# A change to a kernel

A Trainium2 kernel in raw Bass. Each change is traced through the code before it is run; then its result is given, and at the end why.

## The inputs

From the reference program:

~~~python
D_MODEL = 1024
BATCH = 1
SEQ = 256
DEPTH = 2
N_MIXERS = 2
N_A = (DEPTH + 1) // 2
N_B = DEPTH // 2
SSM_EXPAND = 2
D_INNER = SSM_EXPAND * D_MODEL
SSM_HEAD_DIM = 64
SSM_HEADS = D_INNER // SSM_HEAD_DIM
SSM_GROUPS = 8
SSM_HPG = SSM_HEADS // SSM_GROUPS
SSM_STATE = 128
CONV_K = 4
CONV_DIM = D_INNER + 2 * SSM_GROUPS * SSM_STATE
SSM_IN_DIM = D_INNER + CONV_DIM + SSM_HEADS
NORM_GROUP = D_INNER // SSM_GROUPS
CHUNK = 128
DT_MIN = 0.001
DT_MAX = 0.1
MLA_HEADS = 16
Q_LORA = 384
KV_LORA = 256
QK_NOPE = 64
QK_ROPE = 32
V_DIM = 64
QK_DIM = QK_NOPE + QK_ROPE
MLA_IN_DIM = Q_LORA + KV_LORA + QK_ROPE
ROPE_THETA = 10000.0
Q_BLOCK = 128
D_FF = 2816
EPS = 1e-6
DEPTH_2 = 1
CHUNK_2 = 64
MLSTM_HEADS = 4
MLSTM_HD = D_MODEL // MLSTM_HEADS
MLSTM_W = MLSTM_HEADS * MLSTM_HD
DIFF_HEADS = 8
DIFF_HD = D_MODEL // (2 * DIFF_HEADS)
DIFF_W = DIFF_HEADS * 2 * DIFF_HD
RET_HEADS = 4
RET_HD = D_MODEL // RET_HEADS
RET_W = RET_HEADS * RET_HD
N_IN = sum(IN_SIZES)
def setup_inputs(seed=0):
    out = dict(first_inputs(seed))
    for name, value in second_inputs(seed + 1).items():
        if name != "x":
            out[name + "_2"] = value
    return out
def setup_inputs(seed=0):
    import zlib
    import numpy as np
    out = dict(_drawn_inputs(seed))
    spreads = {}
    factors = {'mla_q_a_norm': 6.337,
     'mla_q_norm': 6.525,
     'mla_k_norm': 6.452,
     'diff_lambda_2': 5.429,
     'diff_subln_2': 2.903}
    for name, (base, spread) in spreads.items():
        noise = np.random.default_rng([zlib.crc32(name.encode()), seed]).standard_normal(out[name].shape)
        drawn = base * np.exp(spread * noise) if base else spread * noise
        out[name] = __import__('jax').numpy.asarray(drawn.astype(out[name].dtype))
    for name, factor in factors.items():
        out[name] = (out[name] * factor).astype(out[name].dtype)
    return out
~~~

## The kernel

This version passes the check below. Parts that the changes do not touch are left out, as marked.

~~~python
import math
from contextlib import ExitStack
import numpy as np
import concourse.bass as bass
from concourse import mybir
FP32 = mybir.dt.float32
FP32R = mybir.dt.float32r
I32 = mybir.dt.int32
ALU = mybir.AluOpType
ACT = mybir.ActivationFunctionType
AX = mybir.AxisListType
P = 128
# ... lines 13 to 27 left out
MH, QL, KVL, DN, DR, DV = 16, 384, 256, 64, 32, 64
DQ = DN + DR
HR = DR // 2
# ... lines 31 to 67 left out
def build(nc, x, positions, norm_w, ffn_w_gate, ffn_w_up, ffn_w_down, ssm_w_in, ssm_conv_w,
# ... lines 69 to 73 left out
    with ctx:
# ... lines 75 to 96 left out
            return Block(BLK, [(lambda t, h=h: t[:, h * DM:(h + 1) * DM].rearrange("p (k n) -> p k n", k=1),
                                v[:, bass.ds(2 * j + h, 1), :]) for h in range(2)])
        def natural_blocks(w, c0, chunks, width=512):
            n0 = len(blocks)
            for c in range(chunks):
                for h in range(2):
                    blocks.append(rows_block(w, 4 * h, 4, c0 + c * width, width))
            return n0
        def feature_blocks(w, c0, pairs):
            n0 = len(blocks)
            for c in range(pairs):
                blocks.append(rows_block(w, 0, KD, c0 + c * 2 * P, 2 * P))
            return n0
        def out_blocks(w, ks):
            n0 = len(blocks)
            for c in range(ks // 2):
                blocks.append(rows_block(w, 2 * c, 2, 0, DM))
            return n0
        FFN_W = [(ffn_w_gate[0, 0], ffn_w_up[0, 0], ffn_w_down[0, 0]),
                 (ffn_w_gate[0, 1], ffn_w_up[0, 1], ffn_w_down[0, 1]),
                 (ffn_w_gate[1, 0], ffn_w_up[1, 0], ffn_w_down[1, 0]),
                 (ffn_w_gate[1, 1], ffn_w_up[1, 1], ffn_w_down[1, 1]),
                 (w_ffn_in_2[0], w_ffn_in_2[0], w_ffn_out_2[0])]
        N = {}
        def ffn_add(i):
            wg, wu, wd = FFN_W[i]
            N[f"ffn{i}"] = ffn_blocks(wg, wu, FF if i == 4 else 0, wd)
        ffn_add(0)
        win = ssm_w_in[0]
        N["z"] = natural_blocks(win, 0, 1)
        N["bc0"] = feature_blocks(win, 2 * D_INNER, 1)
        N["dt"] = len(blocks)
        blocks.append(rows_block(win, 0, KD, D_INNER + XBC, SSM_HEADS))
        N["bc"] = feature_blocks(win, 2 * D_INNER + 2 * P, 7) - 1
        N["xs"] = feature_blocks(win, D_INNER, 8)
        N["z_rest"] = natural_blocks(win, 512, 3) - 2
        N["ssm_out"] = out_blocks(ssm_w_out[0], D_INNER // P)
        ffn_add(1)
        ffn_add(2)
# ... lines 136 to 142 stand in the diff
                          rows_block(mla_w_kv_b[0], 0, 2, g * 4 * (DN + DV), 4 * (DN + DV)))
        N["mla_out"] = out_blocks(mla_w_out[0], KD)
        ffn_add(3)
        N["mv"] = natural_blocks(in2, C_MV, 1)
        N["mqk0"] = feature_blocks(in2, C_MQ, 1)
        N["if"] = len(blocks)
        blocks.append(rows_block(in2, 0, KD, C_MI, 2 * LH))
        N["mqk"] = feature_blocks(in2, C_MQ + 2 * P, 7) - 1
        N["mv_rest"] = natural_blocks(in2, C_MV + 512, 1)
        N["mo"] = natural_blocks(in2, C_MO, 2)
        N["gm"] = natural_blocks(in2, C_G, 2)
        N["mlstm_out"] = out_blocks(w_mlstm_out_2[0], KD)
        N["dqk"] = feature_blocks(in2, C_DQ, 8)
        N["dv"] = natural_blocks(in2, C_DV, 2)
        N["gd"] = natural_blocks(in2, C_G + DM, 1)
        N["rv"] = natural_blocks(in2, C_RV, 1)
        natural_blocks(in2, C_G + DM + 512, 1)
        natural_blocks(in2, C_RV + 512, 1)
        N["diff_out"] = out_blocks(w_diff_out_2[0], KD)
        N["rqk"] = feature_blocks(in2, C_RQ, 8)
        N["rg"] = natural_blocks(in2, C_RG, 2)
        N["gr"] = natural_blocks(in2, C_G + 2 * DM, 2)
        N["ret_out"] = out_blocks(w_ret_out_2[0], KD)
        N["y_out"] = out_blocks(w_out_2[0], KD)
        ffn_add(4)
        NB = len(blocks)
        raw = [sb(f"raw{s}", [P, BLK], align=LINE) for s in range(SLOTS)]
        whi = [sb(f"whi{s}", [P, BLK], FP32R, align=LINE) for s in range(SLOTS)]
        wlo = [sb(f"wlo{s}", [P, BLK], FP32R, align=LINE) for s in range(SLOTS)]
        raw_loaded = [sem(f"raw_loaded{s}") for s in range(SLOTS)]
        hi_done, lo_done, block_used = sem("hi_done"), sem("lo_done"), sem("block_used")
        xs_ = sb("x_sb", [P, NT, DM])
        xn = sb("xn", [P, NT, DM])
        XT = sb("XT", [P, KD, 2, SEQ], FP32R, align=LINE)
        aT = sb("aT", [P, 2, 2 * SEQ], FP32R, align=LINE)
        aTh, aTl = aT[:, 0, :], aT[:, 1, :]
        XTh, XTl = XT[:, :, 0, :], XT[:, :, 1, :]
        ident = sb("ident", [P, P])
        causal = sb("causal", [P, TRI])
# ... lines 182 to 198 left out
        PS = ctx.enter_context(nc.psum_tensor("PS", [P, 8, 512], FP32))
# ... lines 200 to 277 left out
        def mul_out_part(pe, n, lefts, t, k, first, last, bank=lambda t, c: psD[:, 2 * t + c, :], halves=(0, 1)):
# ... lines 279 to 283 left out
        def mul_out(pe, n, it, lefts, first, last, bank=lambda t, c: psD[:, 2 * t + c, :], by_half=None):
# ... lines 285 to 322 left out
        def mul_features(pe, n, bank, it=0):
# ... lines 324 to 481 left out
        def ffn_act(act, i, at, norm):
# ... lines 483 to 491 left out
            hi_upto(act, at, n0 + 2)
# ... lines 493 to 512 left out
            hi_upto(act, at, at.n + 1)
        def ffn_dve(dve, i, at, norm):
# ... lines 515 to 536 left out
            lo_upto(dve, at, n0 + 1)
            dve.wait_ge(S_N["row_done"], ROWS_OF_RSTD[norm])
            gate_sum(0, UP, n0 + 1)
            lo_upto(dve, at, n0 + 2)
# ... lines 541 to 556 left out
            lo_upto(dve, at, at.n)
        def hi_upto(act, at, n):
            while at.n <= min(n, NB - 1):
                split_hi(act, at.n)
                at.n += 1
        def lo_upto(dve, at, n):
            while at.n <= min(n, NB - 1):
                split_lo(dve, at.n)
                at.n += 1
# ... lines 566 to 654 left out
        def norm_dve(dve, i, col, add, at=None, upto=None, Xh=XTh, Xl=XTl):
# ... lines 656 to 659 left out
            if upto is not None:
                lo_upto(dve, at, upto)
# ... lines 662 to 699 left out
        def left_act(act, S, Xh, base=0):
# ... lines 701 to 704 left out
        def left_dve(dve, S, Xh, Xl, base=0):
# ... lines 706 to 709 left out
        def project_pe(pe, S, n, Xh, Xl, base=0, by_tile=None, by_half=None):
# ... lines 711 to 724 left out
        qn_row = sb("qn_row", [P, DQ])
        kn_row = sb("kn_row", [P, DQ])
        q_gain = sb("q_gain", [DQ, 1])
        k_gain = sb("k_gain", [DN, 1])
# ... lines 729 to 731 left out
        krot = sb("krot", [P, NT, DR])
# ... lines 733 to 921 left out
        def ssm_act(act, at):
            nd, nx, nz, no = N["dt"], N["bc"], N["z_rest"], N["ssm_out"]
            row_act(act, 1, PS[:, 2, 0:SEQ])
            hi_upto(act, at, N["bc0"])
            scaled_act(act, 1)
            hi_upto(act, at, nd)
# ... lines 928 to 931 left out
            hi_upto(act, at, nd + 2)
            act.wait_ge(A["in"], 48)
            act.activation(expa[:, :], alog[:, :], ACT.Exp).then_inc(A["e"], 1)
            for i in range(NXB + 1):
                hi_upto(act, at, nx + i + 2)
# ... lines 937 to 965 left out
            for g in range(-1, SSM_G):
# ... lines 967 to 981 left out
                hi_upto(act, at, nz + Z_AHEAD[g + 1])
# ... lines 983 to 989 left out
            for g in range(1, SSM_G):
                hi_upto(act, at, no + g + 1)
                high(g)
            hi_upto(act, at, no + 9)
# ... lines 994 to 997 left out
        def ssm_dve(dve, at, own):
# ... lines 999 to 1001 left out
            lo_upto(dve, at, nd + 2)
# ... lines 1003 to 1029 left out
            for i in range(NXB):
                lo_upto(dve, at, nx + i + 2)
# ... lines 1032 to 1056 left out
            for g in range(-1, SSM_G):
# ... lines 1058 to 1076 left out
                lo_upto(dve, at, nz + Z_AHEAD[g + 1])
# ... lines 1078 to 1085 left out
            for g in range(1, SSM_G):
                lo_upto(dve, at, no + g + 1)
                low(g)
            lo_upto(dve, at, no + 8)
# ... lines 1090 to 1130 left out
        q_nat = sb("q_nat", [P, 2, NT, 4, DQ], where=mla_ctx)
        k_nat = sb("k_nat", [P, 2, NT, 4, DQ], where=mla_ctx)
        v_nat = sb("v_nat", [P, NT, MH, DV], where=mla_ctx)
        qT = sb("qT", [DQ, MH, SEQ], where=mla_ctx)
        kT = sb("kT", [DQ, MH, SEQ], where=mla_ctx)
        hss, hvar, hrs = (sb(n, [P, 4, 3, NT, 4], where=mla_ctx) for n in "head_sums head_var head_rs".split())
# ... lines 1137 to 1147 left out
        M = sems("mla", "in gain1 trig_in trig_out mask sq var r cn ct ch cl qcopied sqq sqk vcopied qv kv qr kr rot roped qn qp krr kb kn "
                        "turned tc s nm e pt ptc o od lt lh ll")
        RW = KVL + DR
        def mla_tables_pool(pool, own):
            for i in range(HR):
                m = pool.memset(freq[:, i:i + 1], float(np.float32(1.0) / np.float32(ROPE_THETA) ** np.float32(2 * i / DR)))
# ... lines 1154 to 1161 left out
        def mla_tables_dve(dve, own):
            dve.wait_ge(M["in"], 80)
            own.link(dve.tensor_tensor(q_gain[0:DN, :], q_gain[0:DN, :], k_gain[:, :], ALU.mult))
# ... lines 1165 to 1188 left out
        FILLS = {1: ("q", 1, 0, 5), 2: ("k", 1, 0, 5), 3: ("q", 1, 1, 5), 4: ("k", 1, 1, 5),
                 5: ("q", 2, 0, 5), 6: ("q", 2, 1, 5), 7: ("k", 2, 0, 5), 8: ("k", 2, 1, 5),
                 9: ("q", 3, 0, 5), 10: ("q", 3, 1, 5), 11: ("k", 3, 0, 5), 13: ("k", 3, 1, 5)}
        FILL_ORDER = FIRST_FILLS + [FILLS[h] for h in sorted(FILLS)]
        OUT_TURN = {7: 0, 11: 1, 14: 2}
        OUT_BANK = [3, 5, 5, 5]
        def fill_count(kind, g, half):
            return [f[:3] for f in FILL_ORDER].index((kind, g, half)) + 1
        def q_of(g):
            return q_nat[:, g % 2, :, :, :]
        def k_of(g):
            return k_nat[:, g % 2, :, :, :]
        def kv_out(g):
            return KV_BANKS[g].rearrange("p t (h e) -> p t h e", e=DN + DV)
        def each(r, width):
            return r.unsqueeze(3).to_broadcast([P, NT, 4, width])
        def mla_pe(pe):
            nq, nk = N["cq"], N["kvr"]
            G = [psG[:, t, 0:QL] for t in range(NT)]
            mul_first_rows(pe, nq, 4, G, QL, XTh, XTl, None)
            H = [PS[:, 6 + t, 0:RW] for t in range(NT)]
            def turn_c(k_tiles):
                for c in k_tiles:
                    for t in range(NT):
                        o = C_AT[c] * SEQ + t * P
                        m = pe.transpose(flatD[:, o:o + P], cn[:, t, c * P:(c + 1) * P], ident[:, :])
                    m.then_inc(M["ct"], 1)
            def q_part(g, part):
                mul_rows(pe, N[f"q{g}"], 0, 0, 3, 4 * DQ, [Q_BANKS[g][:, t, 0:4 * DQ] for t in range(NT)], True, True,
                         Xh=cTh, Xl=cTl, ready=lambda k: (M["cl"], k + 1), part=part)
            def kv_part(g, part):
                mul_rows(pe, N[f"kv{g}"], 0, 3, 2, 4 * (DN + DV), [KV_BANKS[g][:, t, :] for t in range(NT)], True, True,
                         Xh=cTh, Xl=cTl, ready=lambda k: (M["cl"], k + 1), part=part)
            def turn_heads(kind, g, half, bank):
                i = fill_count(kind, g, half)
                if i > 4:
                    pe.wait_ge(M["tc"], i - 1)
                if kind == "k":
# ... lines 1227 to 1233 stand in the diff
                        m = pe.transpose(PS[0:DQ, bank, h * SEQ + t * P:h * SEQ + (t + 1) * P],
                                         src[:, t, 2 * half + h, :], ident[:, :])
                m.then_inc(M["turned"], 1)
            mul_rows(pe, nk, 0, 0, 4, RW, H, True, False)
            mul_rows(pe, nk + 1, 0, 4, 4, RW, H, False, True, part=range(2))
            pe.wait_ge(M["cn"], 2)
            turn_c(range(3))
            mul_rows(pe, nk + 1, 0, 4, 4, RW, H, False, True, part=range(2, 4))
            q_part(0, range(3))
            q_part(1, range(2))
            pe.wait_ge(M["cn"], 4)
            turn_c(range(3, 5))
            q_part(1, range(2, 3))
# ... lines 1247 to 1261 stand in the diff
                    pe.wait_ge(M["nm"], h)
                o = psG[:, 0, :]
                pe.matmul(o[:, 0:P], qT[:, h, 0:P], kT[:, h, 0:P], start=True, stop=True)
                pe.matmul(o[:, P:TRI], qT[:, h, P:SEQ], kT[:, h, :], start=True, stop=True).then_inc(M["s"], 1)
            def head_out(g):
                pe.wait_ge(M["ptc"], g + 1)
                if g % 4 == 0:
                    pe.wait_ge(M["vcopied"], g // 4 + 1)
                    if g:
                        pe.wait_ge(M["od"], g // 4)
                o = [psS[:, t * 256 + (g % 4) * DV:t * 256 + (g % 4 + 1) * DV] for t in range(NT)]
                pe.matmul(o[0], probT[:, g % 2, 0:P], v_nat[:, 0, g, :], start=True, stop=True)
                pe.matmul(o[1], probT[:, g % 2, P:2 * P], v_nat[:, 0, g, :], start=True, stop=False)
                pe.matmul(o[1], probT[:, g % 2, 2 * P:TRI], v_nat[:, 1, g, :], start=False, stop=True).then_inc(M["o"], 1)
            def turn_prob(g):
                pe.wait_ge(M["e"], 2 * g + 2)
                if g:
                    pe.wait_ge(M["ptc"], g)
                for c in range(3):
                    m = pe.transpose(psT[:, c * P:(c + 1) * P], prob[:, g % 2, c * P:(c + 1) * P], ident[:, :])
                m.then_inc(M["pt"], 1)
            def turn_out(b):
                pe.wait_ge(M["od"], b + 1)
                if b == 0:
                    pe.wait_ge(M["qcopied"], 4)
                else:
                    pe.wait_ge(M["tc"], fill_count("k", 3, b - 1) if b < 3 else len(FILL_ORDER))
                    pe.wait_ge(M["ll"], b)
                for c in range(2):
                    for t in range(NT):
                        m = pe.transpose(PS[:, OUT_BANK[b], (2 * c + t) * P:(2 * c + t + 1) * P],
                                         xn[:, t, (2 * b + c) * P:(2 * b + c + 1) * P], ident[:, :])
                m.then_inc(M["lt"], 1)
            def left_of(b):
                return [(lambda t, k=k: XTh[:, k, t * P:(t + 1) * P], lambda t, k=k: XTl[:, k, t * P:(t + 1) * P])
                        for k in (2 * b, 2 * b + 1)]
            def project_part(p):
                b, t, k = p // 4, 1 - p // 2 % 2, p % 2
                if p % 4 == 0:
                    pe.wait_ge(M["ll"], b + 1)
                    wait_block(pe, N["mla_out"] + b)
                if p == 2:
                    pe.wait_ge(M["kn"], 4)
                m = mul_out_part(pe, N["mla_out"] + b, left_of(b), t, k, b == 0, False)
                if p % 4 == 3:
                    m.then_inc(block_used, 1)
            PARTS = {9: [0], 10: [1], 11: [2], 12: [3], 13: [4], 14: [5], 15: [6, 7], 16: [8]}
            for h in range(MH + 2):
                if h < MH:
                    scores(h)
                if h in FILLS:
                    if h == 13:
                        pe.wait_ge(M["ll"], 2)
                    turn_heads(*FILLS[h])
                if 1 <= h <= MH:
# ... lines 1317 to 1336 stand in the diff
                if h in OUT_TURN:
                    turn_out(OUT_TURN[h])
            project_part(9)
            turn_out(3)
            project_part(10)
            project_part(11)
            pe.wait_ge(M["ll"], 4)
            last_product(pe, N["mla_out"] + 3, left_of(3), BY_HALF, 5)
        def mla_act(act, at):
            nq, nk = N["cq"], N["kvr"]
            hi_upto(act, at, nq + 3)
            act.wait_ge(block_used, nq + 2)
            act.wait_ge(S_N["rstd_done"], 5)
            for t in range(NT):
                act.activation(cn[:, t, 0:QL], psG[:, t, 0:QL], ACT.Square, scale=rstd[:, t:t + 1],
                               accum_out=mss[:, 0, t:t + 1]).then_inc(M["sq"], 1)
            hi_upto(act, at, N["q1"])
            def c_hi(c):
                act.wait_ge(M["ct"], min(2 * (c // 2) + 2, 3) if c < 3 else 5)
                o = C_AT[c] * SEQ
                act.activation(cTh[:, c, :], flatD[:, o:o + SEQ], ACT.Copy, scale=cols[2][:, 64 + c:65 + c])\
                   .then_inc(M["ch"], 1)
            def q_copy(g):
                act.wait_ge(block_used, N[f"q{g}"] + 1)
                if g >= 2:
                    act.wait_ge(M["turned"], fill_count("q", g - 2, 1))
                act.activation(q_of(g), Q_BANKS[g][:, :, 0:4 * DQ].rearrange("p t (h d) -> p t h d", d=DQ), ACT.Copy)\
                   .then_inc(M["qcopied"], 1)
            def q_square(g):
                act.wait_ge(M["qcopied"], g + 1)
                if g:
                    act.wait_ge(M["qv"], g)
                act.activation(sq_q, Q_BANKS[g][:, :, 0:4 * DQ].rearrange("p t (h d) -> p t h d", d=DQ) if g < 2 else q_of(g),
                               ACT.Square).then_inc(M["sqq"], 1)
            def kv_copy(g):
                act.wait_ge(block_used, N[f"kv{g}"] + 1)
                if g:
                    act.wait_ge(M["kv"], g)
                act.activation(sq_k, kv_out(g)[:, :, :, 0:DN], ACT.Square).then_inc(M["sqk"], 1)
                act.activation(v_nat[:, :, 4 * g:4 * g + 4, :], kv_out(g)[:, :, :, DN:DN + DV], ACT.Copy)\
                   .then_inc(M["vcopied"], 1)
            def turned(kind, g, half, bank):
                i = fill_count(kind, g, half)
                act.wait_ge(M["turned"], i)
                dst, h = (qT if kind == "q" else kT), 4 * g + 2 * half
                act.activation(dst[:, h:h + 2, :], PS[0:DQ, bank, :].rearrange("p (h n) -> p h n", h=2), ACT.Copy,
                               scale=q_gain[:, 0:1] if kind == "q" else 1.0).then_inc(M["tc"], 1)
            for c in range(3):
                c_hi(c)
            act.wait_ge(block_used, nk + 2)
            for t in range(NT):
                act.activation(cn[:, t, QL:QL + KVL], PS[:, 6 + t, 0:KVL], ACT.Square, scale=rstd[:, t:t + 1],
                               accum_out=mss[:, 1, t:t + 1]).then_inc(M["sq"], 1)
                act.activation(krot[:, t, :], PS[:, 6 + t, KVL:RW], ACT.Square, scale=rstd[:, t:t + 1],
                               accum_out=mss[:, 2, t:t + 1]).then_inc(M["sq"], 1)
            hi_upto(act, at, N["kv0"])
            q_copy(0)
            q_square(0)
            hi_upto(act, at, N["kv1"])
            for c in range(3, 5):
                c_hi(c)
            q_copy(1)
# ... lines 1399 to 1405 stand in the diff
            def left_hi(b):
                act.wait_ge(M["lt"], b + 1)
                act.activation(XTh[:, 2 * b:2 * b + 2, :], PS[:, OUT_BANK[b], :].rearrange("p (k n) -> p k n", k=2), ACT.Copy)\
                   .then_inc(M["lh"], 1)
            for h in range(MH + 2):
                if h in FILLS:
                    turned(*FILLS[h])
                if h < MH:
                    act.wait_ge(M["nm"], h + 1)
                    if h >= 2:
                        act.wait_ge(M["pt"], h - 1)
                    for t, sl in enumerate((slice(0, P), slice(P, TRI))):
                        act.activation(prob[:, h % 2, sl], sS[:, h % 2, sl], ACT.Exp, scale=DQ ** -0.5,
                                       bias=nmx[:, h % 2, t:t + 1], accum_out=psum_[:, t, h:h + 1]).then_inc(M["e"], 1)
                if 1 <= h <= MH:
                    g = h - 1
                    act.wait_ge(M["pt"], g + 1)
                    if g >= 2:
                        act.wait_ge(M["o"], g - 1)
                    act.activation(probT[:, g % 2, :], psT[:, 0:TRI], ACT.Copy).then_inc(M["ptc"], 1)
                if h == 0:
# ... lines 1427 to 1445 stand in the diff
                if h == 12:
                    left_hi(1)
                    hi_upto(act, at, N["mla_out"] + 2)
                if h == 13:
                    hi_upto(act, at, N["mla_out"] + 3)
                if h == 15:
                    left_hi(2)
                if h == 16:
                    hi_upto(act, at, N["mla_out"] + 4)
            left_hi(3)
            hi_upto(act, at, N["mla_out"] + 5)
        def mla_dve(dve, at, own):
            nq, nk = N["cq"], N["kvr"]
            lo_upto(dve, at, nk + 1)
            dve.wait_ge(M["sq"], 2)
            dve.tensor_scalar(mvar[:, 0, :], mss[:, 0, :], 1.0 / QL, EPS, ALU.mult, ALU.add).then_inc(M["var"], 1)
            dve.wait_ge(M["r"], 1)
            for t in range(NT):
                dve.tensor_scalar(cn[:, t, 0:QL], psG[:, t, 0:QL], mrs[:, 0, t:t + 1], rstd[:, t:t + 1], ALU.mult, ALU.mult)\
                   .then_inc(M["cn"], 1)
            dve.wait_ge(M["trig_out"], 1)
            sin, cos = trig[:, 0, :, :], trig[:, 1, :, :]
            g1, g2 = (qn_row[:, c:c + HR].unsqueeze(1).to_broadcast([P, NT, HR]) for c in (DN, DN + HR))
            for j, (a, b) in enumerate(((cos, g1), (sin, g2), (cos, g2), (sin, g1))):
                m = dve.tensor_tensor(rot[:, j, :, :], a, b, ALU.mult)
            m.then_inc(M["rot"], 1)
            lo_upto(dve, at, N["q0"])
            def c_lo(c):
                dve.wait_ge(M["ch"], min(2 * (c // 2) + 2, 3) if c < 3 else 5)
                o = C_AT[c] * SEQ
                dve.scalar_tensor_tensor(out=cTl[:, c, :], in0=flatD[:, o:o + SEQ], scalar=cols[2][:, 64 + c:65 + c],
                                         in1=cTh[:, c, :].bitcast(FP32), op0=ALU.mult, op1=ALU.subtract)\
                   .then_inc(M["cl"], 1)
            def q_sums(g):
                dve.wait_ge(M["sqq"], g + 1)
                dve.tensor_reduce(out=hss[:, g, 0, :, :], in_=sq_q[:, :, :, 0:DN], axis=AX.X, op=ALU.add)
                own.link(dve.tensor_reduce(out=hss[:, g, 1, :, :], in_=sq_q[:, :, :, DN:DQ], axis=AX.X, op=ALU.add))
                dve.tensor_scalar(hvar[:, g, 0, :, :], hss[:, g, 0, :, :], 1.0 / DN, EPS, ALU.mult, ALU.add)
                dve.tensor_scalar(hvar[:, g, 1, :, :], hss[:, g, 1, :, :], 1.0 / DR, EPS, ALU.mult, ALU.add).then_inc(M["qv"], 1)
            def k_sums(g):
# ... lines 1486 to 1491 stand in the diff
                if g >= 2:
                    dve.wait_ge(M["turned"], fill_count("k", g - 2, 1))
                dve.tensor_tensor(k_of(g)[:, :, :, 0:DN], kv_out(g)[:, :, :, 0:DN], each(hrs[:, g, 2, :, :], DN), ALU.mult)\
                   .then_inc(M["kn"], 1)
            for c in range(3):
                c_lo(c)
            lo_upto(dve, at, N["q1"])
            dve.wait_ge(M["sq"], 6)
            dve.tensor_scalar(mvar[:, 1, :], mss[:, 1, :], 1.0 / KVL, EPS, ALU.mult, ALU.add)
            dve.tensor_scalar(mvar[:, 2, :], mss[:, 2, :], 1.0 / DR, EPS, ALU.mult, ALU.add).then_inc(M["var"], 1)
            dve.wait_ge(M["r"], 2)
            for t in range(NT):
                dve.tensor_scalar(cn[:, t, QL:QL + KVL], PS[:, 6 + t, 0:KVL], mrs[:, 1, t:t + 1], rstd[:, t:t + 1],
                                  ALU.mult, ALU.mult).then_inc(M["cn"], 1)
            own.link(dve.tensor_tensor(mrs[:, 2, :], mrs[:, 2, :], rstd[:, :], ALU.mult))
            for t in range(NT):
# ... lines 1508 to 1517 stand in the diff
            for j, (a, b) in enumerate(((k1, cos), (k2, sin), (k2, cos), (k1, sin))):
                m = dve.tensor_tensor(ktmp[:, j, :, :], a, b, ALU.mult)
            own.link(m)
            dve.tensor_tensor(k1, ktmp[:, 0, :, :], ktmp[:, 1, :, :], ALU.subtract)
            own.link(dve.tensor_tensor(k2, ktmp[:, 2, :, :], ktmp[:, 3, :, :], ALU.add))
# ... lines 1523 to 1536 stand in the diff
                dve.wait_ge(M["lh"], b + 1)
                dve.tensor_tensor(XTl[:, 2 * b:2 * b + 2, :], PS[:, OUT_BANK[b], :].rearrange("p (k n) -> p k n", k=2),
                                  XTh[:, 2 * b:2 * b + 2, :].bitcast(FP32), ALU.subtract).then_inc(M["ll"], 1)
            def out_done(g):
                hs = slice(4 * g, 4 * g + 4)
                own.link(dve.reciprocal(rsum[:, :, hs], psum_[:, :, hs]))
                dve.wait_ge(M["o"], 4 * g + 4)
                dve.tensor_tensor(xn[:, :, g * 256:(g + 1) * 256].rearrange("p t (h d) -> p t h d", h=4),
                                  psS.rearrange("p (t h d) -> p t h d", t=NT, h=4), each(rsum[:, :, hs], DV), ALU.mult)\
                   .then_inc(M["od"], 1)
            for h in range(MH + 2):
                if h < MH:
                    dve.wait_ge(M["s"], h + 1)
                    if h >= 2:
                        dve.wait_ge(M["e"], 2 * h - 2)
                    for t, sl in enumerate((slice(0, P), slice(P, TRI))):
                        m = dve.tensor_tensor_reduce(out=sS[:, h % 2, sl], in0=psG[:, 0, sl], in1=notyet[:, sl],
                                                     scale=1.0, scalar=-3.0e38, op0=ALU.add, op1=ALU.max,
                                                     accum_out=mx[:, h % 2, t:t + 1])
# ... lines 1556 to 1583 stand in the diff
                    lo_upto(dve, at, N["mla_out"] + 1)
                if h == 12:
                    left_lo(1)
                if h == 13:
                    out_done(2)
                    lo_upto(dve, at, N["mla_out"] + 2)
                if h == 14:
                    lo_upto(dve, at, N["mla_out"] + 3)
                if h == 15:
                    left_lo(2)
                if h == 17:
                    out_done(3)
            left_lo(3)
            lo_upto(dve, at, N["mla_out"] + 4)
        def mla_pool(pool, own):
            half = neghalf[:, 0:1]
            pool.wait_ge(M["var"], 1)
            pool.tensor_tensor(mrs[:, 0, :], mvar[:, 0, :], neghalf[:, 0:NT], ALU.pow).then_inc(M["r"], 1)
            pool.wait_ge(M["var"], 2)
            pool.tensor_tensor(mrs[:, 1:3, :], mvar[:, 1:3, :], half.unsqueeze(2).to_broadcast([P, 2, NT]), ALU.pow)\
                .then_inc(M["r"], 1)
            def flat_kinds(a, g, lo, hi):
                return a[:, g, lo:hi, :, :].rearrange("p k t h -> p (k t h)")
            def rope(g):
                pool.wait_ge(M["qcopied"], g + 1)
                if g:
                    pool.wait_ge(M["roped"], g)
                q1, q2 = q_of(g)[:, :, :, DN:DN + HR], q_of(g)[:, :, :, DN + HR:DQ]
                for j, a in enumerate((q1, q2, q2, q1)):
                    m = pool.tensor_tensor(rtmp[:, j, :, :, :], a, rot[:, j, :, :].unsqueeze(2).to_broadcast([P, NT, 4, HR]),
                                           ALU.mult)
                own.link(m)
                pool.tensor_tensor(q1, rtmp[:, 0, :, :, :], rtmp[:, 1, :, :, :], ALU.subtract)
                pool.tensor_tensor(q2, rtmp[:, 2, :, :, :], rtmp[:, 3, :, :, :], ALU.add).then_inc(M["roped"], 1)
            def q_root(g):
                pool.wait_ge(M["qv"], g + 1)
                pool.tensor_tensor(flat_kinds(hrs, g, 0, 2), flat_kinds(hvar, g, 0, 2), neghalf[:, 0:4 * NT * 2], ALU.pow)\
                    .then_inc(M["qr"], 1)
            def k_root(g):
                pool.wait_ge(M["kv"], g + 1)
                pool.tensor_tensor(flat_kinds(hrs, g, 2, 3), flat_kinds(hvar, g, 2, 3), neghalf[:, 0:4 * NT], ALU.pow)\
                    .then_inc(M["kr"], 1)
            def q_norm(g):
                pool.wait_ge(M["qr"], g + 1)
                pool.wait_ge(M["roped"], g + 1)
                pool.wait_ge(M["sqq"], g + 1)
                q = q_of(g)
                pool.tensor_tensor(q[:, :, :, 0:DN], q[:, :, :, 0:DN], each(hrs[:, g, 0, :, :], DN), ALU.mult)
                pool.tensor_tensor(q[:, :, :, DN:DQ], q[:, :, :, DN:DQ], each(hrs[:, g, 1, :, :], DR), ALU.mult)\
                    .then_inc(M["qp"], 1)
            pool.wait_ge(M["rot"], 1)
            rope(0)
            q_root(0)
            rope(1)
# ... lines 1638 to 1650 stand in the diff
        V = sb("V", [P, NT, LH * LDV], where=b2)
        Y = sb("Y", [P, NT, DM], where=b2)
        GT = sb("GT", [P, NT, DM], where=b2)
        HTh = sb("HTh", [P, KD, SEQ], FP32R, where=b2, align=LINE)
        HTl = sb("HTl", [P, KD, SEQ], FP32R, where=b2, align=LINE)
        gain_row = sb("gain_row", [P, DM], where=b2)
        lam_row = sb("lam_row", [P, 4, DHD], where=b2)
        sub_row = sb("sub_row", [P, 2 * DHD], where=b2)
        gbias = sb("gbias", [LH, 2], where=b2)
        lcol = sb("lcol", [P, 2, NT, LH], where=b2)
        lsum = sb("lsum", [P, 2], where=b2)
        neglam = sb("neglam", [P, 1], where=b2)
        oss = sb("oss", [P, 16, NT], where=b2)
        ovar = sb("ovar", [P, 16, NT], where=b2)
        ors = sb("ors", [P, 16, NT], where=b2)
        den = sb("den", [P, 3, NT], where=b2)
        dmx = sb("dmx", [P, 2, NT, 2], where=b2)
        dnm = sb("dnm", [P, 2, NT, 2], where=b2)
        dsum = sb("dsum", [P, 2, NT, 2], where=b2)
        dinv = sb("dinv", [P, 4, NT], where=b2)
        dmix = sb("dmix", [P, NT], where=b2)
        zss = sb("zss", [P, NT, 2], where=b2)
        zvar = sb("zvar", [P, NT, 2], where=b2)
        with ExitStack() as sub:
            gate_w = sb("gate_w", [P, TRI], where=sub)
            W = sb("W", [P, TRI], where=sub)
            rdec = sb("rdec", [P, LH, TRI], where=sub)
        with ExitStack() as sub:
            dist = sb("dist", [P, TRI], where=sub)
            U = sb("U", [P, 2, 2, TRI], where=sub)
            AW = sb("AW", [P, TRI], where=sub)
            AWT = sb("AWT", [P, TRI], where=sub)
            RV = sb("RV", [P, NT, DM], where=sub)
        b2.close()
        later = notyet
        grow = Y[0:LH, :, :].rearrange("p t (r n) -> p (t r) n", n=SEQ)
        G_F, G_E, G_LN, G_D, G_Q, G_I, G_B, G_CM = range(8)
        B = sems("b2", "in x0 e gr gcolt gcol acc tap silu cp gev vone hs yv fcp s seg w W o sq var r h "
                       "lt lh ll dm nm de aw at atc ssq lam dtab rtab zsq zvar zr half")
# ... lines 1690 to 1840 left out
        def values_act(act, at, n, dst):
            for c in range(2):
                hi_upto(act, at, n + 2 * c + 3)
# ... lines 1844 to 1847 left out
        def gate_act(act, at, n, c, func, free):
            hi_upto(act, at, n + 2 * c + 3)
# ... lines 1850 to 1866 left out
        def features_act(act, at, n):
            hi_upto(act, at, n + 9)
        def features_dve(dve, at, n):
            for i in range(8):
                lo_upto(dve, at, n + i + 2)
# ... lines 1872 to 1877 left out
        def b2_act(act, at):
            Vh = V[:, :, :].rearrange("p t (h n) -> p t h n", n=LDV)
            row_act(act, 6, PS[:, 2, 0:SEQ])
            hi_upto(act, at, N["mqk0"])
            scaled_act(act, 6)
            hi_upto(act, at, N["if"])
# ... lines 1884 to 1888 left out
            hi_upto(act, at, N["if"] + 2)
            n = N["mqk"]
            for i in range(9):
                hi_upto(act, at, n + i + 2)
# ... lines 1893 to 1905 left out
            hi_upto(act, at, N["mv_rest"] + 3)
# ... lines 1907 to 1909 left out
            for h in range(LH):
                hi_upto(act, at, N["mo"] + h + 2)
# ... lines 1912 to 1919 left out
            hi_upto(act, at, N["mlstm_out"] + 4)
            features_act(act, at, N["dqk"])
            values_act(act, at, N["dv"], lambda c: V[:, :, c * 512:(c + 1) * 512])
            for h in range(DH + 1):
                hi_upto(act, at, filled(h))
# ... lines 1925 to 1949 left out
            hi_upto(act, at, N["diff_out"] + 4)
# ... lines 1951 to 1955 left out
            for h in range(LH):
                hi_upto(act, at, N["rg"] + h + 2)
# ... lines 1958 to 1963 left out
            hi_upto(act, at, N["ret_out"] + 4)
            left_act(act, B, HTh, 12)
            hi_upto(act, at, N["y_out"] + 5)
# ... lines 1967 to 2016 left out
        def b2_dve(dve, at, own):
            scaled_dve(dve, 6, 48)
            lo_upto(dve, at, N["if"] + 2)
# ... lines 2020 to 2059 left out
            for i in range(8):
                lo_upto(dve, at, N["mqk"] + i + 2)
# ... lines 2062 to 2073 left out
            lo_upto(dve, at, N["mv_rest"] + 3)
            dve.wait_ge(B["gcol"], 1)
            for h in range(LH + 1):
                if h < LH:
                    lo_upto(dve, at, N["mo"] + h + 1)
# ... lines 2079 to 2100 left out
                if h < LH:
# ... lines 2102 to 2106 left out
                    lo_upto(dve, at, N["mo"] + h + 2)
            dve.wait_ge(B["h"], LH)
            gate_out_dve(dve, 1)
            lo_upto(dve, at, N["mlstm_out"] + 1)
            left_dve(dve, B, HTh, HTl)
            lo_upto(dve, at, N["mlstm_out"] + 4)
# ... lines 2113 to 2125 left out
            lo_upto(dve, at, N["dv"] + 5)
            for h in range(DH + 3):
# ... lines 2128 to 2166 left out
                lo_upto(dve, at, filled(h))
            left_dve(dve, B, HTh, HTl, 4)
            lo_upto(dve, at, N["diff_out"] + 4)
            add_gated(dve, own, N["diff_out"] + 4, 6)
            features_dve(dve, at, N["rqk"])
            lo_upto(dve, at, N["rg"] + 1)
# ... lines 2173 to 2176 left out
            for h in range(LH + 1):
# ... lines 2178 to 2189 left out
                lo_upto(dve, at, N["rg"] + h + 2)
            dve.wait_ge(B["h"], 2 * LH + DH)
            gate_out_dve(dve, 7)
            lo_upto(dve, at, N["ret_out"] + 1)
            left_dve(dve, B, HTh, HTl, 8)
            lo_upto(dve, at, N["ret_out"] + 4)
# ... lines 2196 to 2204 left out
            lo_upto(dve, at, N["y_out"] + 4)
# ... lines 2206 to 2237 left out
        def _(sp):
# ... lines 2239 to 2270 left out
            sp.dma_start(qn_row[:, :], mla_q_norm[0:1, :].to_broadcast([P, DQ])).then_inc(M["in"], 16)
            sp.dma_start(kn_row[:, :], mla_k_norm[0:1, :].to_broadcast([P, DQ])).then_inc(M["in"], 16)
            sp.dma_start(k_gain[:, :], mla_k_norm[0:1, 0:DN].rearrange("i d -> d i")).then_inc(M["in"], 16)
            sp.wait_ge(M["gain1"], 1)
            sp.dma_start(q_gain[0:DN, :], mla_q_norm[0:1, 0:DN].rearrange("i d -> d i")).then_inc(M["in"], 16)
# ... lines 2276 to 2281 left out
            stream(N["cq"], N["mla_out"] + 4)
# ... lines 2283 to 2329 left out
        def _(act):
# ... lines 2331 to 2336 left out
            hi_upto(act, at, 2)
# ... lines 2338 to 2354 left out
        def _(dve):
# ... lines 2356 to 2376 left out
            norm_dve(dve, 5, 40, adds(dve, 5, BY_HALF, N["mla_out"] + 4, lambda t: 1.0))
# ... lines 2378 to 2418 left out
~~~

## The check

Each version is built for the chip and then run in the instruction-level simulator with its race detector on. The run must end, and the outputs must be finite and agree with the reference within bounds. A version can fail by a data race, a semaphore race, a deadlock, NaN or inf, wrong values, a read of memory that it has not written, or a refusal by the build. The simulator fills memory that was never written with NaN and refuses most reads of bytes that still belong to an earlier tile. The race detector takes semaphore waits and drains, with what follows from them, as order. Queue order serves between TensorE's matmuls and transposes, except in the row-tile case below; on another engine it does not order a compute instruction's write after an earlier compute instruction's read, whatever the distance. It also counts as data races, when nothing orders them, two engines on one PSUM bank and 32-partition quadrant, reads included; two matmuls from different row tiles of one tiling mode into one bank and quadrant; and two Pool instructions in which different Q7 cores both read or both write the same 16 partitions, the cores being counted from each operand's start partition. A wait on an engine's compute instruction covers its earlier compute instructions. Most reads of SBUF or PSUM bytes last written under another tensor's name are refused, padding included.

## Change 1, to the kernel above

~~~diff
--- before.py
+++ after.py
@@ -136,7 +136,7 @@
         mw = mla_w_in[0]
         N["cq"] = natural_blocks(mw, 0, 1, QL)
         N["kvr"] = natural_blocks(mw, QL, 1, KVL + DR)
-        HEAD_BLOCKS = [("q", 0), ("q", 1), ("kv", 0), ("kv", 1), ("q", 2), ("q", 3), ("kv", 2), ("kv", 3)]
+        HEAD_BLOCKS = [("q", 0), ("q", 1), ("kv", 0), ("kv", 1), ("q", 2), ("kv", 2), ("q", 3), ("kv", 3)]
         for kind, g in HEAD_BLOCKS:
             N[f"{kind}{g}"] = len(blocks)
             blocks.append(rows_block(mla_w_q_b[0], 0, 3, g * 4 * DQ, 4 * DQ) if kind == "q" else
@@ -1227,7 +1227,7 @@
                     pe.wait_ge(M["kb"], NT)
                     pe.wait_ge(M["kn"], g + 1)
                 else:
-                    pe.wait_ge(*((M["qp"], g) if g else (M["qn"], 1)))
+                    pe.wait_ge(*((M["qp"], 1) if g == 2 else (M["qn"], min(g + 1, 3))))
                 src = k_of(g) if kind == "k" else q_of(g)
                 for h in range(2):
                     for t in range(NT):
@@ -1247,15 +1247,12 @@
             pe.wait_ge(M["krr"], 1)
             kv_part(0, range(2))
             kv_part(1, range(2))
-            pe.wait_ge(M["qcopied"], 1)
-            q_part(2, range(1))
-            pe.wait_ge(M["qcopied"], 2)
+            pe.wait_ge(M["sqq"], 2)
             for f in FIRST_FILLS[0:2]:
                 turn_heads(*f)
-            q_part(2, range(1, 2))
+            q_part(2, range(2))
             for f in FIRST_FILLS[2:4]:
                 turn_heads(*f)
-            q_part(2, range(2, 3))
             def scores(h):
                 pe.wait_ge(M["tc"], max(fill_count(kind, h // 4, h % 4 // 2) for kind in "qk"))
                 if h:
@@ -1317,20 +1314,21 @@
                     turn_prob(h - 1)
                 if h >= 2:
                     head_out(h - 2)
+                if h == 0:
+                    q_part(2, range(2, 3))
                 if h == 1:
-                    pe.wait_ge(M["qcopied"], 3)
-                    q_part(3, range(1))
-                if h == 2:
-                    q_part(3, range(1, 3))
-                if h == 3:
                     pe.wait_ge(M["kn"], 2)
                     kv_part(2, range(1))
-                if h == 4:
+                if h == 2:
                     kv_part(2, range(1, 2))
-                if h == 7:
+                if h == 3:
+                    pe.wait_ge(M["qcopied"], 3)
+                if h in (3, 4, 5):
+                    q_part(3, range(h - 3, h - 2))
+                if h == 6:
                     pe.wait_ge(M["kn"], 3)
                     kv_part(3, range(1))
-                if h == 8:
+                if h == 7:
                     kv_part(3, range(1, 2))
                 for p in PARTS.get(h, []):
                     project_part(p)
@@ -1399,7 +1397,7 @@
             q_square(1)
             hi_upto(act, at, N["q2"])
             kv_copy(0)
-            hi_upto(act, at, N["q3"])
+            hi_upto(act, at, N["kv2"])
             kv_copy(1)
             for f in FIRST_FILLS:
                 turned(*f)
@@ -1427,19 +1425,17 @@
                     q_copy(2)
                     q_square(2)
                 if h == 1:
-                    hi_upto(act, at, N["kv2"])
-                if h == 2:
+                    hi_upto(act, at, N["q3"])
+                if h == 3:
+                    kv_copy(2)
                     hi_upto(act, at, N["kv3"])
-                if h == 3:
+                if h == 5:
+                    hi_upto(act, at, N["mla_out"])
+                if h == 6:
                     q_copy(3)
                     q_square(3)
-                if h == 5:
-                    kv_copy(2)
-                if h == 6:
-                    hi_upto(act, at, N["mla_out"])
                 if h == 8:
                     left_hi(0)
-                if h == 9:
                     kv_copy(3)
                 if h == 10:
                     hi_upto(act, at, N["mla_out"] + 1)
@@ -1486,6 +1482,13 @@
                 dve.wait_ge(M["sqk"], g + 1)
                 own.link(dve.tensor_reduce(out=hss[:, g, 2, :, :], in_=sq_k, axis=AX.X, op=ALU.add))
                 dve.tensor_scalar(hvar[:, g, 2, :, :], hss[:, g, 2, :, :], 1.0 / DN, EPS, ALU.mult, ALU.add).then_inc(M["kv"], 1)
+            def q_norm(g):
+                q = q_of(g)
+                dve.wait_ge(M["qr"], g + 1)
+                dve.tensor_tensor(q[:, :, :, 0:DN], q[:, :, :, 0:DN], each(hrs[:, g, 0, :, :], DN), ALU.mult)
+                dve.wait_ge(M["roped"], g + 1)
+                dve.tensor_tensor(q[:, :, :, DN:DQ], q[:, :, :, DN:DQ], each(hrs[:, g, 1, :, :], DR), ALU.mult)\
+                   .then_inc(M["qn"], 1)
             def k_norm(g):
                 dve.wait_ge(M["kr"], g + 1)
                 dve.wait_ge(M["vcopied"], g + 1)
@@ -1508,10 +1511,9 @@
                 m = dve.scalar_tensor_tensor(out=krot[:, t, :], in0=PS[:, 6 + t, KVL:RW], scalar=mrs[:, 2, t:t + 1],
                                              in1=kn_row[:, DN:DQ], op0=ALU.mult, op1=ALU.mult)
             m.then_inc(M["krr"], 1)
-            lo_upto(dve, at, N["kv0"])
+            q_sums(0)
             for c in range(3, 5):
                 c_lo(c)
-            q_sums(0)
             lo_upto(dve, at, N["kv1"])
             dve.wait_ge(M["krr"], 1)
             k1, k2 = krot[:, :, 0:HR], krot[:, :, HR:DR]
@@ -1523,14 +1525,10 @@
             for t in range(NT):
                 dve.tensor_copy(k_nat[:, :, t, :, DN:DQ], krot[:, t, :].unsqueeze(1).unsqueeze(1).to_broadcast([P, 2, 4, DR]))\
                    .then_inc(M["kb"], 1)
+            q_norm(0)
             k_sums(0)
+            lo_upto(dve, at, N["q2"])
             q_sums(1)
-            lo_upto(dve, at, N["q2"])
-            dve.wait_ge(M["qr"], 1)
-            dve.tensor_tensor(q_of(0)[:, :, :, 0:DN], q_of(0)[:, :, :, 0:DN], each(hrs[:, 0, 0, :, :], DN), ALU.mult)
-            dve.wait_ge(M["roped"], 1)
-            dve.tensor_tensor(q_of(0)[:, :, :, DN:DQ], q_of(0)[:, :, :, DN:DQ], each(hrs[:, 0, 1, :, :], DR), ALU.mult)\
-               .then_inc(M["qn"], 1)
             k_norm(0)
             k_sums(1)
             def left_lo(b):
@@ -1556,28 +1554,30 @@
                     own.link(m)
                     dve.tensor_scalar(nmx[:, h % 2, :], mx[:, h % 2, :], -DQ ** -0.5, None, ALU.mult).then_inc(M["nm"], 1)
                 if h == 0:
-                    lo_upto(dve, at, N["q3"])
+                    lo_upto(dve, at, N["kv2"])
+                    q_norm(1)
                 if h == 1:
                     k_norm(1)
                     q_sums(2)
                 if h == 2:
-                    lo_upto(dve, at, N["kv2"])
+                    lo_upto(dve, at, N["q3"])
                 if h == 3:
+                    k_sums(2)
+                if h == 4:
                     lo_upto(dve, at, N["kv3"])
-                if h == 4:
-                    q_sums(3)
                 if h == 5:
                     out_done(0)
-                    k_sums(2)
+                    k_norm(2)
                 if h == 6:
-                    k_norm(2)
+                    q_sums(3)
                 if h == 7:
                     lo_upto(dve, at, N["mla_out"])
                 if h == 8:
                     left_lo(0)
+                    q_norm(3)
+                    k_sums(3)
                 if h == 9:
                     out_done(1)
-                    k_sums(3)
                 if h == 10:
                     k_norm(3)
                 if h == 11:
@@ -1638,13 +1638,14 @@
             k_root(0)
             q_root(1)
             k_root(1)
-            q_norm(1)
-            for g in (2, 3):
-                pool.wait_ge(M["sqq"], g + 1)
-                rope(g)
-                q_root(g)
-                q_norm(g)
+            pool.wait_ge(M["sqq"], 3)
+            rope(2)
+            q_root(2)
+            q_norm(2)
             k_root(2)
+            pool.wait_ge(M["sqq"], 4)
+            rope(3)
+            q_root(3)
             k_root(3)
         b2 = ExitStack()
         QK = sb("QK", [P, 2 * KD, SEQ], where=b2)
~~~

### Trace

1. Diff in order.
- HEAD_BLOCKS: swaps q3 and kv2, so the order is q0 q1 kv0 kv1 q2 kv2 q3 kv3. This touches the block indices and `block_used`.
- `turn_heads`: q waits become `qn` 1, 2, then `qp` 1 for g=2, then `qn` 3.
- PE preamble: the waits `qcopied` 1 and 2 become `sqq` 2, and the q2 parts move.
- PE loop: q2 part 2 at h=0, kv2 at 1 and 2, q3 at 3 to 5, kv3 at 6 and 7.
- ACT: the hi splits, `q_copy(3)`, `kv_copy(2)` and `kv_copy(3)` move.
- DVE: a new `q_norm` for g=0, 1, 3; `lo_upto(kv0)` removed; `q_sums`, `k_sums`, `k_norm` and the lo splits move.
- Pool: `q_norm` only for g=2, and the order of the roots changes.

2. Is block order still consumption order? PE uses q0, q1, kv0, kv1, then finishes q2 in h=0, kv2 in h=2, q3 in h=5, kv3 in h=7, and mla_out begins at h=9. `block_used` thus counts in index order, so `block_used >= N[..]+1` in `q_copy` and `kv_copy` still means the right block. Parts are q: range(2)+range(2,3) and range(0,1),(1,2),(2,3); kv: (0,1),(1,2). Each k tile comes once, beginning with 0.

3. Splits against use.
- q2: hi before `kv_copy(0)`, lo before `q_sums(1)`; PE needs it after two fills.
- kv2: hi before `kv_copy(1)`, lo in DVE h=0; PE h=1.
- q3: hi in ACT h=1, lo in DVE h=2; PE h=3.
- kv3: hi in ACT h=3, lo in DVE h=4; PE h=6.
- mla_out: hi in ACT h=5, lo in DVE h=7; PE h=9.

SLOTS and the split bodies are not printed. With 3 slots, a split needs use of the block three earlier: kv3 needs q2, used in h=0, and mla_out needs kv2, used in h=2. Even with 2 slots, mla_out needs q3, used in PE h=5, and PE h=5 needs only ACT's h=4 work (`tc` 8, `e` 10, `ptc` 4). No cycle appears.

4. Does removing `lo_upto(kv0)` with `q_sums(0)` first hang? `q_sums(0)` waits `sqq` 1. ACT gives it after hi of kv0 and `q_copy(0)`, which waits for q0 used. PE's q0 needs `cl` 3 and lo of q0, both earlier on DVE. DVE then does `c_lo(3)` and `c_lo(4)` on `ch` 5; PE `turn_c(range(3, 5))` needs only `cn` 4, already given. `lo_upto(kv1)` covers kv0 before `kv_part(0)`. No loop closes here.

5. `q_norm(0)` now precedes `k_sums(0)`. It waits `qr` 1: Pool does rope(0) on `qcopied` 1 and `rot` 1, then `q_root(0)` on `qv` 1. All are earlier. Pool then runs rope(1), k_root(0) on `kv` 1, q_root(1) on `qv` 2, k_root(1) on `kv` 2. DVE supplies those in the order kv1, qv2, then `k_norm(0)` on `kr` 1, then kv2. Of Pool's work `k_norm(0)` needs only k_root(0), which precedes q_root(1), so this proceeds.

6. Why is `sqq` 2 on PE enough? Formerly `qn` 1 followed `q_sums(1)`, which waited `sqq` 2, so the first fills lay behind the Square's read of Q_BANKS[1]. Now `qn` 1 is earlier and no longer implies that read. The new `pe.wait_ge(M["sqq"], 2)` supplies it directly, and covers both copies and Square(0) as earlier ACT work. Can it hang? `q_square(1)` waits `qv` 1, from `q_sums(0)`, before anything PE is now holding back. It closes.

7. Is the first write of `q_norm` ordered with ACT and Pool? It writes 0:DN after only `qr` g+1. Pool's `q_root(g)` follows `rope(g)`, which waited `qcopied` g+1, so the copy is covered. The Squares for g=0 and 1 read PSUM. For g=3, `qr` 4 follows `qv` 4, hence `sqq` 4. The DN:DQ part waits `roped` g+1. `hrs` is covered by `qr`. Pool's q_norm(2) keeps its `sqq`, `roped` and `qr` waits. Operands are SBUF fp32, legal on DVE.

8. Counts. DVE increments `qn` for 0, 1, 3: values 1, 2, 3. PE waits min(g+1,3): 1, 2, and 3 for g=3. `qp` reaches 1 by g=2 alone. Each semaphore has one engine incrementing it, so neither can be met by another engine.

9. Overwrites of `q_nat`. `q_copy(2)` waits for fill q(0,1) to be turned, in the preamble; `q_copy(3)` at ACT h=6 waits for q(1,1), turned in PE h=3. PE read them after `qn`, so DVE's writes are ordered too. `sq_q`: `q_square(2)` waits `qv` 2 and `q_square(3)` waits `qv` 3 (DVE h=1). `sq_k`: `kv_copy(2)` waits `kv` 2, and `kv_copy(3)` `kv` 3 from DVE h=3.

10. Loop by hand.
- h=0: PE scores(0), then the q2 end; ACT exp, then `q_copy(2)`, `q_square(2)`. DVE q_norm(1) on `qr` 2 and `roped` 2.
- h=1: PE fill q(1,0) wants `qn` 2, then `kn` 2. DVE h=1 gives `kn` 2 after scores(1), which PE issued first. `q_sums(2)` waits `sqq` 3 from ACT h=0.
- h=3: ACT `kv_copy(2)` after kv2's use in h=2. DVE `k_sums(2)` waits `sqk` 3; ACT's exp wants `nm` 4, given earlier in that trip. PE waits `qcopied` 3.
- h=5: fill q(2,0) wants `qp` 1, needing `qv` 3 only. DVE `out_done(0)` wants `o` 4 from PE h=5 head_out(3), then `k_norm(2)` wants `kr` 3.
- h=6: PE waits `kn` 3; ACT `q_copy(3)` after q3's use in h=5; DVE `q_sums(3)` waits `sqq` 4.
- h=7: PE `turn_out(0)` waits `od` 1 and `qcopied` 4.
- h=8: ACT `left_hi(0)`, `kv_copy(3)`; DVE `left_lo(0)`, `q_norm(3)` on `qr` 4, `k_sums(3)` on `sqk` 4.
- h=9: PE fill q(3,0) on `qn` 3.
- h=10: `k_norm(3)` gives `kn` 4, wanted by PE in h=11.

11. PSUM banks. Does kv2 at h=1 collide with ACT's `q_copy(2)` reading Q_BANKS[2]? KV_BANKS and Q_BANKS are defined in left-out lines. The printed waits fit a KV pair guarded by `kn` and a Q pair guarded by `qcopied`: p==2 waits `kn` 4, and bank 3 in `turn_out(0)` waits `qcopied` 4. On that reading kv2 waits `kn` 2, which covers the DVE read and, through `vcopied` 2, ACT's. q3 waits `qcopied` 3. An overlap of kv2 with q2's banks would be a race, but nothing printed shows one.

12. Out-product banks: p0 at h=9 waits `ll` 1, which follows `left_hi(0)`, after `q_copy(3)` on ACT. Head values: head_out(8) waits `vcopied` 3 (ACT h=3), head_out(12) `vcopied` 4 (ACT h=8). Both are timely.

13. Weighing: every moved wait has an earlier producer, and counts agree. The riskiest new access is the first fill into a bank that `q_square(1)` may still read, closed by `pe.wait_ge(M["sqq"], 2)`. What remains is the unseen bank map for kv2 at h=1. The forecast is a pass, with a data race there as the alternative.

Verdict before the run: it passes the check (chance of passing: 85 in 100).

### Result

The version passed the check. It also gave the right result on a Trainium2 chip.

## Why change 1 passed

A near version failed with a data race:

~~~text
PsumBankConflict: PSUM bank conflict (core 0): PE WRITE(PS) and the earlier Activation READ(PS) both use PSUM bank 4, partitions 0-31, and nothing orders them: the earlier instruction is Activation instruction #450 and engine PE is only synchronized with Activation instructions through #449.
Prior Instruction I-1802 : ACT Activation wait:S[mla_qv]>=1 out=[dt.float32@cn_set:[[1280, 128], [640, 2], [1, 384]]] in=[dt.float32@PS_set+2048:[[4096, 128], [512, 2], [1, 384]], 0, 1, 0] func=ActivationFunctionType.Square  update:S[mla_sqq]++1
[cut]
~~~

From that version to this one:

~~~diff
--- before.py
+++ after.py
@@ -1248,5 +1248,5 @@
             kv_part(0, range(2))
             kv_part(1, range(2))
-            pe.wait_ge(M["qcopied"], 2)
+            pe.wait_ge(M["sqq"], 2)
             for f in FIRST_FILLS[0:2]:
                 turn_heads(*f)
~~~

The likeliest break was the first fills. Before the change, DVE ran `q_sums(1)`, which waits `sqq` 2, ahead of the product that raised `qn` to 1. So PE's `qn` 1 wait also covered `q_square(1)`. Now `q_norm(0)` precedes `k_sums(0)` and `q_sums(1)`, and `qn` 1 no longer says anything about that Square. It still reads `Q_BANKS[1]` from PSUM, because g < 2.

`pe.wait_ge(M["sqq"], 2)` before `FIRST_FILLS[0:2]` restores the order. It cannot hang: `q_square(1)` waits only `qcopied` 2 and `qv` 1, and `q_sums(0)` gives the latter earlier.

The near version had `qcopied` 2 in that place. The message names Activation #450, a Square that waits `mla_qv` 1 and updates `mla_sqq`. It reads PS from element 2048, two runs of 384 elements that start 512 apart, so banks 4 and 5. PE was synchronized only through #449, likely `q_copy(1)`. The PE write into bank 4 is likely a q transpose of the first fills, since a k fill's `kn` 1 already follows `q_sums(1)`.

The rule comes from the message and the PSUM page of the Trainium skill: two engines on one bank and quadrant need a semaphore between them, reads included. The near version was not run on a chip as far as shown.

The trace in hindsight. The forecast was right. Step 6 decided it: `qn` 1 no longer implies the Square's read of `Q_BANKS[1]`, and `sqq` 2 supplies it. Step 3 rested on the unseen `SLOTS` and split bodies, and step 11 on the unseen bank map. The pass settles both doubts for the simulator's check: no race of kv2 with q2's banks was reported, and no slot cycle appeared. The correct result on the chip agrees but does not itself prove the order.

To carry over. When a producer is moved earlier on its engine, list what the old position made its semaphore imply about other engines' reads of the same PSUM bank. Then look for a wait on the last reader, not just on a copy before it.
